# A change to a kernel

A Trainium2 kernel in Tile for eight cores. Each change is traced through the code before it is run; then its result is given, and at the end why.

## The inputs

From the reference program:

~~~python
D_MODEL = 1024
BATCH = 1
SEQ = 1024
DEPTH = 1
D_FF = 2816
POOL_WIDTH = D_MODEL // 2
POOL_WINDOWS = (2, 4, 8, 16)
N_POOL_GROUPS = len(POOL_WINDOWS)
POOL_GROUP = POOL_WIDTH // N_POOL_GROUPS
N_SB_HEADS = 8
SB_HEAD_DIM = 64
SB_WIDTH = N_SB_HEADS * SB_HEAD_DIM
Q_BLOCK = 128
IN_WIDTH = POOL_WIDTH + 3 * SB_WIDTH + 2 * D_MODEL
RMS_EPS = 1e-6
kernel_name = "macaron_pool_stickbreaking_gated_hybrid"
_drawn_inputs = setup_float32
def setup_float32(seed: int = 0) -> dict:
    key = jax.random.key(0)
    ks = jax.random.split(key, 20)
    f32 = jnp.float32
    def w(k, shape, fan_in):
        return jax.random.normal(k, shape, f32) * (fan_in ** -0.5)
    def gain(k, shape):
        return 1.0 + 0.05 * jax.random.normal(k, shape, f32)
    L = DEPTH
    return {
        "x": jax.random.normal(ks[0], (BATCH, SEQ, D_MODEL), f32),
        "ffn1_norm": gain(ks[1], (L, D_MODEL)),
        "ffn1_w_gate_up": w(ks[2], (L, D_MODEL, 2 * D_FF), D_MODEL),
        "ffn1_w_down": w(ks[3], (L, D_FF, D_MODEL), D_FF),
        "mix_norm": gain(ks[4], (L, D_MODEL)),
        "w_in": w(ks[5], (L, D_MODEL, IN_WIDTH), D_MODEL),
        "pool_w_group": w(ks[6], (L, N_POOL_GROUPS, POOL_GROUP, POOL_GROUP), POOL_GROUP),
        "pool_scale": gain(ks[7], (L, POOL_WIDTH)),
        "w_branch_pool": w(ks[8], (L, POOL_WIDTH, D_MODEL), POOL_WIDTH),
        "w_branch_attn": w(ks[9], (L, SB_WIDTH, D_MODEL), SB_WIDTH),
        "w_out": w(ks[10], (L, D_MODEL, D_MODEL), D_MODEL),
        "ffn2_norm": gain(ks[11], (L, D_MODEL)),
        "ffn2_w_gate_up": w(ks[12], (L, D_MODEL, 2 * D_FF), D_MODEL),
        "ffn2_w_down": w(ks[13], (L, D_FF, D_MODEL), D_FF),
        "final_norm": gain(ks[14], (D_MODEL,)),
    }
def setup_float32(seed=0):
    import zlib
    import numpy as np
    out = dict(_drawn_inputs(seed))
    spreads = {}
    factors = {'pool_scale': 2.817, 'ffn2_norm': 3.247}
    for name, (base, spread) in spreads.items():
        noise = np.random.default_rng([zlib.crc32(name.encode()), seed]).standard_normal(out[name].shape)
        drawn = base * np.exp(spread * noise) if base else spread * noise
        out[name] = __import__('jax').numpy.asarray(drawn.astype(out[name].dtype))
    for name, factor in factors.items():
        out[name] = (out[name] * factor).astype(out[name].dtype)
    return out
def setup_inputs():
    return {k: jnp.asarray(v).astype(jnp.bfloat16) for k, v in setup_float32(0).items()}
~~~

## The kernel

This version passes the check below.

~~~python
import contextlib
import ml_dtypes
import numpy as np
import concourse.bass as bass
from concourse import mybir
from concourse.libnrt import PhysicalAddress, get_dma_mask_from_physical, logical_to_physical_core_id
BF = mybir.dt.bfloat16
F32 = mybir.dt.float32
ACT = mybir.ActivationFunctionType
ALU = mybir.AluOpType
P = 128
EPS = 1e-6
FF = 1408
CH = [(0, 512), (512, 512), (1024, 384)]
WINDOWS = (2, 4, 8, 16)
def input_shard_spec():
    return {
        "x": (None, ("core_a", "core_b"), None),
        "ffn1_w_down": (None, "hbm", None),
        "ffn2_w_down": (None, "hbm", None),
    }
def _consts():
    i = np.arange(P)
    ident = np.eye(P, dtype=np.float32)
    negt = -(i[:, None] >= i[None, :]).astype(np.float32)
    negone = -np.ones((P, P), np.float32)
    strict = (i[:, None] < i[None, :])
    mask01 = strict.astype(np.float32)
    maskadd = np.where(strict, 0.0, -1e30).astype(np.float32)
    sq = np.concatenate([ident, negt, negone, mask01, maskadd], axis=1)
    band = np.zeros((8, P, 4, P), np.float32)
    halo = np.zeros((8, 16, 4, P), np.float32)
    for r in range(8):
        for g, w in enumerate(WINDOWS):
            for s in range(P):
                pos = r * P + s
                cnt = min(pos + 1, w)
                for d in range(w):
                    if pos - d < 0:
                        break
                    if s - d >= 0:
                        band[r, s - d, g, s] += 1.0 / cnt
                    else:
                        halo[r, 16 + s - d, g, s] += 1.0 / cnt
                band[r, s, g, s] -= 1.0
    bf = ml_dtypes.bfloat16
    return sq.astype(bf), band.reshape(8, P, 512).astype(bf), halo.reshape(8, 16, 512).astype(bf)
def _peer(arm, rank):
    me = arm.logical % 8
    node = arm.node_id_4
    src = logical_to_physical_core_id(arm.logical, node)
    dst = logical_to_physical_core_id(arm.logical - me + rank, node)
    pa = PhysicalAddress.from_phys(dst)
    return pa, get_dma_mask_from_physical(src, dst)
def _fan(arm, per=2):
    me = arm.logical % 8
    taken, out = 0, {}
    order = sorted(range(8), key=lambda r: bin(_peer(arm, r)[1]).count("1"))
    for r in order:
        pa, mask = _peer(arm, r)
        free = mask & ~taken
        es = [e for e in range(16) if free >> e & 1][:per]
        assert len(es) == per
        m = sum(1 << e for e in es)
        taken |= m
        out[r] = (pa, m)
    return out
def kernel(tc, ins, outs):
    nc = tc.nc
    E = mybir.EngineType
    sq_np, band_np, halo_np = _consts()
    sq_d = nc.inline_tensor(sq_np, name="csq")
    band_d = nc.inline_tensor(band_np, name="cband")
    halo_d = nc.inline_tensor(halo_np, name="chalo")
    out = outs[0]
    ORDERED = {E.PE, E.SP, E.Pool}
    es = contextlib.ExitStack()
    with es:
        cp = es.enter_context(tc.sbuf_pool(name="cp", bufs=1))
        wp = es.enter_context(tc.sbuf_pool(name="wp", bufs=12))
        rp = es.enter_context(tc.sbuf_pool(name="rp", bufs=8))
        sb = es.enter_context(tc.sbuf_pool(name="sb", bufs=2))
        ps = es.enter_context(tc.psum_pool(name="ps", bufs=2))
        def mm_tile(name):
            return ps.tile([P, 512], F32, name=name, tag="mm", bufs=4)
        def tr_tile(name):
            return ps.tile([P, 8, P], BF, name=name, tag="tr", bufs=2)
        def acc_tile(name):
            return ps.tile([P, 512], F32, name=name, tag="acc", bufs=2)
        rx1 = cp.tile([P, 1024], BF, name="rx1")
        qkr = cp.tile([P, 8, 256], BF, name="qkr")
        vr = cp.tile([P, 8, P], BF, name="vr")
        hal = cp.tile([P, 512], BF, name="hal")
        otr = cp.tile([P, 4, P], BF, name="otr")
        u2 = cp.tile([P, 2, 8, P], BF, name="u2")
        r2p = cp.tile([P, 1], F32, name="r2p")
        rx2 = cp.tile([P, 1024], BF, name="rx2")
        every = cp.tile([P, 7, 1024], BF, name="every")
        csq = cp.tile([P, 5, P], BF, name="csq_s")
        ident, negt, negone, mask01, maskadd = (csq[:, k, :] for k in range(5))
        sq_v = sq_d[:, :].rearrange("p (a b) -> p a b", a=5)
        xs = [rp.tile([P, 1024], BF, name=f"xs{t}", tag="t2") for t in range(2)]
        nc.scalar.dma_start(out=csq[:, 0:1, :], in_=sq_v[:, 0:1, :])
        nc.sync.dma_start(out=xs[0][:], in_=ins["x"][0, 0:P, :])
        nc.scalar.dma_start(out=xs[1][:], in_=ins["x"][0, P:2 * P, :])
        grow = cp.tile([28, P], BF, name="grow")
        nc.scalar.dma_start(out=grow[0:8, :], in_=ins["ffn1_norm"][0].rearrange("(a p) -> a p", p=P))
        pid = nc.sync.partition_id()
        j = pid % 2
        neghalf = cp.tile([P, 2], F32, name="neghalf")
        nc.gpsimd.memset(neghalf[:], -0.5)
        warm = cp.tile([P, 1], F32, name="warm")
        nc.scalar.activation(warm[:], neghalf[:, 0:1], ACT.Silu)
        nc.vector.memset(qkr[64:P, :, :], 0.0)
        nc.vector.memset(vr[:, :, 64:P], 0.0)
        nc.vector.memset(hal[:], 0.0)
        S_RX1, S_QK, S_V, S_HAL, S_OT, S_U2, S_R2, S_RX2, S_OUT = range(9)
        cc = es.enter_context(tc.collective(
            replica_groups=[list(range(8))],
            shared_outs=[t[:] for t in (rx1, qkr, vr, hal, otr, u2, r2p, rx2, every)],
            sems=S_OUT + 7,
        ))
        es.enter_context(tc.manual_schedule(engines=ORDERED))
        jt = nc.tensor.partition_id() % 2
        def after(dma, *sources):
            for s in sources:
                tc.add_manual_dep(dma.ins, s.ins.name, mybir.DependencyInfo(
                    mybir.DependencyClass.Sync, mybir.DependencyReason.DATA), reason="load behind an exchange")
        def load_gu(n, c, which, pieces=1):
            o, w = CH[c]
            t = wp.tile([P, 8, w], BF, name=f"w{which}{c}_{n}", tag="w")
            col = j * FF + (2 * FF if which == "u" else 0) + o
            src = ins[f"ffn{n}_w_gate_up"][0, :, bass.ds(col, w)].rearrange("(k p) n -> p k n", p=P)
            s = 8 // pieces
            d = [nc.sync.dma_start(out=t[:, a * s:a * s + s, :], in_=src[:, a * s:a * s + s, :]) for a in range(pieces)]
            return t, d[0]
        def load_rows(name, ap, a, b):
            t = wp.tile([P, b - a, 1024], BF, name=name, tag="w")
            d = nc.sync.dma_start(out=t[:], in_=ap.rearrange("(k p) n -> p k n", p=P)[:, a:b, :])
            return t, d
        def load_in(nm, o):
            t = wp.tile([P, 8, 512], BF, name=f"win_{nm}", tag="w")
            d = nc.sync.dma_start(out=t[:], in_=ins["w_in"][0].rearrange("(k p) n -> p k n", p=P)[:, :, o:o + 512])
            return t, d
        DN = ((0, 4), (4, 8), (8, 11))
        wgu, wd = {1: [], 2: []}, {1: [], 2: []}
        wgu[1].append((load_gu(1, 0, "g", 4)[0], load_gu(1, 0, "u", 4)[0]))
        wgu[1].append((load_gu(1, 1, "g", 2)[0], load_gu(1, 1, "u", 2)[0]))
        for a, nm in ((1, "mix_norm"), (2, "ffn2_norm")):
            nc.sync.dma_start(out=grow[8 * a:8 * a + 8, :], in_=ins[nm][0].rearrange("(a p) -> a p", p=P))
        nc.sync.dma_start(out=grow[24:28, :], in_=ins["pool_scale"][0].rearrange("(a p) -> a p", p=P))
        nc.sync.dma_start(out=csq[:, 1:5, :], in_=sq_v[:, 1:5, :])
        xo = cp.tile([P, 1024], BF, name="xo")
        nc.sync.dma_start(out=xo[:], in_=ins["x"][0, bass.ds(j * P, P), :])
        band = cp.tile([P, 4, P], BF, name="band")
        nc.sync.dma_start(out=band[:], in_=band_d[bass.ds(pid, 1), :, :].rearrange("o p (g s) -> (o p) g s", g=4))
        halo = cp.tile([P, 4, P], BF, name="halo")
        nc.vector.memset(halo[:], 0.0)
        nc.sync.dma_start(out=halo[0:16, :, :], in_=halo_d[bass.ds(pid, 1), :, :].rearrange("o p (g s) -> (o p) g s", g=4))
        wgr = cp.tile([P, 4, P], BF, name="wgr")
        nc.sync.dma_start(out=wgr[:], in_=ins["pool_w_group"][0].rearrange("g c d -> c g d"))
        wgu[1].append((load_gu(1, 2, "g")[0], load_gu(1, 2, "u")[0]))
        for a, b in DN:
            wd[1].append(load_rows(f"wd{a}_1", ins["ffn1_w_down"][0], a, b)[0])
        win = {}
        win["k"] = load_in("k", 1024)[0]
        win["q"] = load_in("q", 512)[0]
        mark = cp.tile([P, 8], F32, name="mark")
        marks = []
        def send(fn, engines=(E.Pool,)):
            for arm in tc.SwitchCoreId(list(engines), n=256):
                fn(arm)
            if E.SP not in engines:
                n = len(marks)
                marks.append(nc.gpsimd.memset(mark[:, n:n + 1], 0.0))
                return marks[-1]
        def to_pair(arm, dst, src, sem, one=False):
            pa, mask = _peer(arm, (arm.logical % 8) ^ 1)
            cc.remote_dma(dst, src, remote_sem=cc.sems[sem], pid=pa.pnc, routing_id=pa.rid, dma_engine_mask=1 if one else mask)
        gT = cp.tile([P, 28], F32, name="gT")
        id32 = cp.tile([P, P], F32, name="id32")
        nc.vector.tensor_copy(id32[:], ident)
        class Rms:
            def __init__(self, name):
                self.ss = sb.tile([P, 4], F32, name="ss")
                self.name, self.n, self.ms = name, 0, None
            def add(self, hb, lo, hi):
                junk = sb.tile([P, 512], BF, name="junk", bufs=1)
                nc.scalar.activation(junk[:, 0:hi - lo], hb[:, lo:hi], ACT.Square, scale=1.0 / 32.0, accum_out=self.ss[:, self.n:self.n + 1])
                ms = sb.tile([P, 1], F32, name="ms", bufs=4)
                if self.ms is None:
                    nc.vector.tensor_scalar(ms[:], self.ss[:, 0:1], EPS, None, op0=ALU.add)
                else:
                    nc.vector.tensor_tensor(ms[:], self.ms[:], self.ss[:, self.n:self.n + 1], op=ALU.add)
                self.n += 1
                self.ms = ms
            def done(self):
                r = cp.tile([P, 1], F32, name=self.name)
                nc.gpsimd.tensor_tensor(r[:], self.ms[:], neghalf[:, 0:1], op=ALU.pow)
                return r
        def spread(r, out):
            a = acc_tile("rb")
            nc.tensor.matmul(a[:, 0:P], lhsT=r[:, 0:1].to_broadcast([P, P]), rhs=id32[:], start=True, stop=True)
            nc.scalar.copy(out, a[:, 0:P])
        class Flip:
            def __init__(self, hb, g0, uT):
                self.hb, self.g0, self.uT = hb, g0, uT
                self.tp = {}
            def pe(self, *groups):
                for ks in groups:
                    tp = tr_tile("tp")
                    for i, k in enumerate(ks):
                        nc.tensor.transpose(tp[:, i, :], self.hb[:, k * P:(k + 1) * P], ident)
                        self.tp[k] = (tp, i)
            def act(self, ks):
                for k in ks:
                    tp, i = self.tp[k]
                    nc.scalar.activation(self.uT[:, k, :], tp[:, i, :], ACT.Copy, scale=gT[:, self.g0 + k:self.g0 + k + 1])
            def dve(self, ks):
                tp, i = self.tp[ks[0]]
                a, n = ks[0], len(ks)
                g = gT[:, self.g0 + a:self.g0 + a + n].unsqueeze(2).to_broadcast([P, n, P])
                nc.vector.tensor_tensor(self.uT[:, a:a + n, :], tp[:, i:i + n, :], g, op=ALU.mult)
        class Ffn:
            def __init__(self, n, uT, rb):
                self.n, self.uT, self.rb = n, uT, rb
                self.hT = sb.tile([P, 11, 2, P], BF, name="hT", tag="wide", bufs=1)
            def bank(self):
                return mm_tile("gu")
            def mm(self, bank, which, c, b, ks, ts=slice(0, 2), joint=False):
                w = wgu[self.n][c][which]
                out = bank[:].rearrange("p (w t n) -> p w t n", w=2, t=2)[:, which, ts, :]
                for k in ks:
                    nc.tensor.matmul(out, lhsT=w[:, k, b * P:(b + 1) * P], rhs=self.uT[:, ts, k, :],
                                     start=k == 0 and not (joint and which), stop=k == 7 and not (joint and not which), skip_group_check=joint)
            def finish(self, bank, c, b, ts=slice(0, 2)):
                n = ts.stop - ts.start
                t = sb.tile([P, 2, 2, P], F32, name="gut")
                v = bank[:].rearrange("p (w t n) -> p w t n", w=2, t=2)
                for w in range(2) if n == 2 else (slice(0, 2),):
                    if n == 2:
                        nc.vector.tensor_tensor(t[:, w, :, :], v[:, w, :, :], self.rb[:], op=ALU.mult)
                    else:
                        i = ts.start
                        nc.vector.tensor_tensor(t[:, :, i, :], v[:, :, i, :], self.rb[:, i, :].unsqueeze(1).to_broadcast([P, 2, P]), op=ALU.mult)
                s = sb.tile([P, 2, P], BF, name="silu")
                nc.scalar.activation(s[:, ts, :], t[:, 0, ts, :], ACT.Silu)
                nc.vector.tensor_tensor(self.hT[:, CH[c][0] // P + b, ts, :], s[:, ts, :], t[:, 1, ts, :], op=ALU.mult)
            def chunk(self, c):
                for b in range(CH[c][1] // P):
                    k = self.bank()
                    self.mm(k, 0, c, b, range(8))
                    self.mm(k, 1, c, b, range(8))
                    self.finish(k, c, b)
            def down(self, slot, acc, lo, hi, ks):
                for k in ks:
                    if isinstance(slot, int):
                        w = self.hT[:, k, slot, :]
                    else:
                        w = self.hT[:, k, bass.ds(slot, 1), :].rearrange("p o n -> p (o n)")
                    nc.tensor.matmul(acc, lhsT=w, rhs=wd[self.n][k // 4][:, k % 4, lo:hi], start=k == 0, stop=k == 10)
            def partial(self, slot, rx, sem, resid):
                acc = [acc_tile("dacc") for _ in range(2)]
                tx = rp.tile([P, 1024], BF, name=f"tx{self.n}", tag="t2")
                self.down(slot, acc[0][:], 0, 512, range(11))
                nc.scalar.copy(tx[:, 0:512], acc[0][:])
                self.down(slot, acc[1][:], 512, 1024, range(11))
                nc.vector.tensor_copy(tx[:, 512:1024], acc[1][:])
                sent = send(lambda arm: to_pair(arm, rx[:], tx[:], sem))
                cc.wait_inc(cc.sems[sem], 16, acquire=[rx[:]])
                t = sb.tile([P, 1024], F32, name="resid", tag="mid", bufs=1)
                for n in range(2):
                    s = slice(n * 512, n * 512 + 512)
                    nc.vector.scalar_tensor_tensor(t[:, s], rx[:, s], 0.5, resid[:, s], op0=ALU.mult, op1=ALU.add)
                return t, sent
        def half_add(h, acc, t, lo, hi):
            nc.vector.scalar_tensor_tensor(h[:, lo:hi], acc, 0.5, t[:, lo:hi], op0=ALU.mult, op1=ALU.add)
        xT = sb.tile([P, 2, 8, P], BF, name="xT", tag="mid", bufs=1)
        fx = [Flip(xs[t], 0, xT[:, t]) for t in range(2)]
        gps = acc_tile("gps")
        nc.tensor.matmul(gps[:, 0:8], lhsT=grow[0:8, :], rhs=ident[0:8, 0:8], start=True, stop=True)
        nc.vector.tensor_copy(gT[:, 0:8], gps[:, 0:8])
        F1 = Ffn(1, xT, None)
        b0 = [F1.bank() for _ in range(4)]
        fx[0].pe(range(0, 4), range(4, 8))
        fx[0].dve((0, 1))
        fx[0].dve((2, 3))
        fx[0].act(range(4, 8))
        fx[1].pe(range(0, 4), range(4, 8))
        fx[1].dve((0, 1))
        fx[1].dve((2, 3))
        fx[1].act(range(4, 8))
        for k in range(8):
            for b in range(4):
                F1.mm(b0[b], 0, 0, b, (k,))
        rb1 = cp.tile([P, 2, P], F32, name="rb1")
        rq = [Rms("r1a"), Rms("r1b")]
        for t in range(2):
            rq[t].add(xs[t], 0, 512)
            rq[t].add(xs[t], 512, 1024)
            spread(rq[t].done(), rb1[:, t, :])
        F1.rb = rb1
        for b in range(4):
            F1.mm(b0[b], 1, 0, b, range(8))
            F1.finish(b0[b], 0, b)
        F1.chunk(1)
        gps = acc_tile("gps")
        nc.tensor.matmul(gps[:, 0:28], lhsT=grow[:], rhs=ident[0:28, 0:28], start=True, stop=True)
        nc.vector.tensor_copy(gT[:, 8:28], gps[:, 8:28])
        F1.chunk(2)
        t1, sent = F1.partial(1 - jt, rx1, S_RX1, xo)
        win["x"], d = load_in("x", 0)
        after(d, sent)
        win["v"] = load_in("v", 1536)[0]
        win["g0"] = load_in("g0", 2048)[0]
        h1 = cp.tile([P, 1024], BF, name="h1")
        ao = [acc_tile("dacc") for _ in range(2)]
        F1.down(jt, ao[0][:], 0, 512, range(11))
        half_add(h1, ao[0][:], t1, 0, 512)
        uT = rp.tile([P, 8, P], BF, name="uT", tag="t2")
        f1 = Flip(h1, 8, uT)
        rm = Rms("rmix")
        F1.down(jt, ao[1][:], 512, 1024, range(8))
        f1.pe((0, 1), (2, 3))
        f1.dve((0, 1))
        f1.act((2, 3))
        rm.add(h1, 0, 512)
        F1.down(jt, ao[1][:], 512, 1024, range(8, 11))
        def turned(bank, nm, b, ks):
            for k in ks:
                nc.tensor.matmul(bank[:, b * P:(b + 1) * P], lhsT=win[nm][:, k, b * P:(b + 1) * P], rhs=uT[:, k, :],
                                 start=k == 0 and b == 0, stop=k == 7 and b == 3, skip_group_check=True)
        def turned4(bank, nm, ks):
            for b in range(4):
                turned(bank, nm, b, ks)
        def quad(bank):
            return bank[:].rearrange("p (b n) -> p b n", b=4)
        kp, qp = mm_tile("p_k"), mm_tile("p_q")
        turned4(kp, "k", range(4))
        half_add(h1, ao[1][:, 0:256], t1, 512, 768)
        half_add(h1, ao[1][:, 256:512], t1, 768, 1024)
        f1.pe((4, 5), (6, 7))
        f1.dve((4, 5))
        f1.act((6, 7))
        rm.add(h1, 512, 1024)
        r1 = rm.done()
        turned4(qp, "q", range(4))
        turned4(kp, "k", range(4, 8))
        R1 = cp.tile([P, P], F32, name="R1")
        spread(r1, R1[:])
        R1b = R1[:].unsqueeze(1).to_broadcast([P, 4, P])
        qks = rp.tile([P, 4, 2, P], BF, name="qks", tag="t2")
        nc.vector.tensor_tensor(qks[:, :, 1, :], quad(kp), R1b, op=ALU.mult)
        turned4(qp, "q", range(4, 8))
        nc.vector.scalar_tensor_tensor(qks[:, :, 0, :], quad(qp), 0.125, R1b, op0=ALU.mult, op1=ALU.mult)
        def fan_out(arm, src, dst, sem):
            tr = []
            for h, (pa, m) in _fan(arm).items():
                tr.append(bass.RemoteDMATransfer(
                    dma_engine_mask=m, srcs=[src(h)],
                    dsts=[bass.Dst(dst, rid=pa.rid, pnc=pa.pnc, write_sem=cc.sems[sem].sem)], alu_op=0))
            cc.remote_dma_fused(tr)
        qk_sent = send(lambda arm: fan_out(
            arm, lambda h: qks[(h % 2) * 64:(h % 2) * 64 + 64, h // 2, :, :], qkr[0:64, arm.logical % 8, :], S_QK))
        win["g1"], d = load_in("g1", 2560)
        after(d, qk_sent)
        def rows(nm):
            a = mm_tile(f"p_{nm}")
            for k in range(8):
                nc.tensor.matmul(a[:], lhsT=uT[:, k, :], rhs=win[nm][:, k, :], start=k == 0, stop=k == 7)
            return a
        xpp = rows("x")
        xrow = cp.tile([P, 512], BF, name="xrow")
        nc.vector.tensor_scalar(xrow[:], xpp[:], r1[:, 0:1], None, op0=ALU.mult)
        vp = rows("v")
        vrow = cp.tile([P, 512], BF, name="vrow")
        nc.scalar.activation(vrow[:], vp[:], ACT.Copy, scale=r1[:, 0:1])
        def halo_v(arm):
            pa, mask = _peer(arm, (arm.logical + 1) % 8)
            m = sum(1 << e for e in [e for e in range(16) if mask >> e & 1][:4])
            cc.remote_dma(hal[0:16, :], xrow[112:128, :], remote_sem=cc.sems[S_HAL], pid=pa.pnc, routing_id=pa.rid, dma_engine_mask=m)
            fan_out(arm, lambda h: vrow[:, h * 64:(h + 1) * 64], vr[:, arm.logical % 8, 0:64], S_V)
        v_sent = send(halo_v)
        cc.wait_inc(cc.sems[S_QK], 16, acquire=[qkr[:]])
        cc.wait_inc(cc.sems[S_HAL], 4, acquire=[hal[:]])
        cc.wait_inc(cc.sems[S_V], 16, acquire=[vr[:]])
        wbp, d = load_rows("wbp", ins["w_branch_pool"][0], 0, 4)
        after(d, v_sent)
        win["g2"] = load_in("g2", 3072)[0]
        win["g3"] = load_in("g3", 3584)[0]
        wba, _ = load_rows("wba", ins["w_branch_attn"][0], 0, 4)
        wo = [load_rows("wo0", ins["w_out"][0], 0, 4)[0]]
        th = cp.tile([P, 16, P], BF, name="th")
        def gate(gi):
            a = mm_tile("gl")
            turned4(a, f"g{gi}", range(8))
            t = sb.tile([P, 4, P], F32, name="glr")
            nc.vector.tensor_tensor(t[:], quad(a), R1b, op=ALU.mult)
            nc.scalar.activation(th[:, 4 * gi:4 * gi + 4, :], t[:], ACT.Tanh, scale=0.5)
        gate(0)
        gate(1)
        sp_all = sb.tile([P, 36, P], BF, name="sp", tag="wide", bufs=1)
        ssum_all = sb.tile([P, 28, P], BF, name="ssum", tag="mid", bufs=1)
        sp, ssum = [], []
        for jj in range(8):
            o = jj * (17 - jj) // 2
            sp.append(sp_all[:, o:o + 8 - jj, :])
            o -= jj
            ssum.append(ssum_all[:, o:o + 7 - jj, :])
        def first_pass(jj):
            for lo, hi in ((4, 8), (0, 4)):
                a0 = max(lo, jj)
                if a0 >= hi:
                    continue
                n = hi - a0
                z = mm_tile("z")
                nc.tensor.matmul(z[:, :n * P], lhsT=qkr[:, jj, P:2 * P], rhs=qkr[:, a0:hi, 0:P], start=True, stop=True)
                nc.scalar.activation(sp[jj][:, a0 - jj:hi - jj, :], z[:, :n * P].rearrange("p (a b) -> p a b", b=P), ACT.Softplus)
            nc.vector.tensor_tensor(sp[jj][:, 0, :], sp[jj][:, 0, :], mask01, op=ALU.mult)
            if jj > 0:
                if jj < 7:
                    nc.vector.tensor_tensor(ssum[jj - 1][:, 1:, :], sp[jj][:, 1:, :], ssum[jj][:], op=ALU.add)
                nc.vector.tensor_copy(ssum[jj - 1][:, 0, :], sp[jj][:, 0, :])
        mpT = rp.tile([P, 8, P], BF, name="mpT", tag="t2")
        def branch(a, w, src, n):
            for b in range(4):
                c = (4 * n + b) * P
                for k in range(4):
                    nc.tensor.matmul(a[:, b * P:(b + 1) * P], lhsT=w[:, k, c:c + P], rhs=src[:, k, :], start=k == 0, stop=k == 3)
        def pool_out(n):
            a = acc_tile("yb")
            branch(a, wbp, y2T, n)
            s = slice(4 * n, 4 * n + 4)
            nc.vector.scalar_tensor_tensor(mpT[:, s, :], th[:, s, :], 1.0, quad(a), op0=ALU.add, op1=ALU.mult)
        first_pass(7)
        first_pass(6)
        first_pass(5)
        yp = acc_tile("yp")
        for g in range(4):
            cs = slice(g * P, (g + 1) * P)
            nc.tensor.matmul(yp[:, cs], lhsT=xrow[:, cs], rhs=band[:, g, :], start=True, stop=False)
            nc.tensor.matmul(yp[:, cs], lhsT=hal[:, cs], rhs=halo[:, g, :], start=False, stop=True)
        ypT = cp.tile([P, 512], BF, name="ypT")
        nc.vector.tensor_copy(ypT[:], yp[:])
        first_pass(4)
        y2 = acc_tile("y2")
        for g in range(4):
            cs = slice(g * P, (g + 1) * P)
            nc.tensor.matmul(y2[:, cs], lhsT=wgr[:, g, :], rhs=ypT[:, cs], start=True, stop=True)
        y2T = cp.tile([P, 4, P], BF, name="y2T")
        nc.vector.tensor_tensor(y2T[:], quad(y2), gT[:, 24:28].unsqueeze(2).to_broadcast([P, 4, P]), op=ALU.mult)
        first_pass(3)
        pool_out(0)
        for jj in (2, 1, 0):
            first_pass(jj)
        oS = rp.tile([64, 1024], BF, name="oS", tag="t2")
        oacc = {4: acc_tile("oacc"), 0: acc_tile("oacc")}
        units = [(4, jj) for jj in (4, 5, 6, 7, 3, 2, 1, 0)] + [(0, jj) for jj in (0, 1, 2, 3)]
        late = []
        def values(lo, jj, at, n):
            hi = lo + 4
            first, last = (4, 0) if lo else (0, 3)
            nc.tensor.matmul(oacc[lo][:, (4 - n) * P:512], lhsT=vr[:, jj, :], rhs=at[:, :n * P], start=jj == first, stop=jj == last, skip_group_check=True)
            if jj == last:
                nc.vector.tensor_copy(oS[:, lo * P:hi * P], oacc[lo][0:64, :])
        for lo, jj in units:
            hi = lo + 4
            a0 = max(lo, jj)
            n = hi - a0
            L = mm_tile("L")
            nc.tensor.matmul(L[:, :n * P], lhsT=qkr[:, jj, P:2 * P], rhs=qkr[:, a0:hi, 0:P], start=True, stop=False)
            if a0 == jj:
                nc.tensor.matmul(L[:, 0:P], lhsT=ident, rhs=maskadd, start=False, stop=False)
            s0 = max(a0, jj + 1)
            if s0 < hi:
                nc.tensor.matmul(L[:, (s0 - a0) * P:n * P], lhsT=negone, rhs=ssum[jj][:, s0 - jj - 1:hi - jj - 1, :], start=False, stop=False)
            nc.tensor.matmul(L[:, :n * P], lhsT=negt, rhs=sp[jj][:, a0 - jj:hi - jj, :], start=False, stop=True)
            at = sb.tile([P, 512], BF, name="at", bufs=4)
            nc.scalar.activation(at[:, :n * P], L[:, :n * P], ACT.Exp)
            late.append((lo, jj, at, n))
            if (lo, jj) == (4, 6):
                pool_out(1)
            if len(late) > 2:
                values(*late.pop(0))
        while late:
            values(*late.pop(0))
        back_sent = send(lambda arm: fan_out(
            arm, lambda h: oS[:, h * P:(h + 1) * P], otr[(arm.logical % 2) * 64:(arm.logical % 2) * 64 + 64, arm.logical % 8 // 2, :], S_OT))
        cc.wait_inc(cc.sems[S_OT], 16, acquire=[otr[:]])
        t, d = load_rows("wo1", ins["w_out"][0], 4, 8)
        after(d, back_sent)
        wo.append(t)
        wgu[2].append((load_gu(2, 0, "g")[0], load_gu(2, 0, "u")[0]))
        gfin = cp.tile([P, 1024], BF, name="gfin")
        gate(2)
        mT = rp.tile([P, 8, P], BF, name="mT", tag="t2")
        oa = [acc_tile("oa") for _ in range(2)]
        def merge(n):
            a = mm_tile("ya")
            branch(a, wba, otr, n)
            s = slice(4 * n, 4 * n + 4)
            ms_ = sb.tile([P, 4, P], BF, name="ms_")
            nc.vector.scalar_tensor_tensor(ms_[:], th[:, 8 + 4 * n:12 + 4 * n, :], 1.0, quad(a), op0=ALU.add, op1=ALU.mult)
            nc.vector.tensor_tensor(mT[:, s, :], mpT[:, s, :], ms_[:], op=ALU.add)
        def out_part(n, ks):
            for k in ks:
                nc.tensor.matmul(oa[n][:], lhsT=mT[:, k, :], rhs=wo[k // 4][:, k % 4, n * 512:(n + 1) * 512], start=k == 0, stop=k == 7)
        merge(0)
        gate(3)
        merge(1)
        out_part(0, range(4))
        out_part(1, range(4))
        h2 = cp.tile([P, 1024], BF, name="h2")
        f2 = Flip(h2, 16, u2[:, 1])
        r2m = Rms("r2o")
        def half2(lo, hi):
            half_add(h2, oa[lo // 512][:, lo % 512:(hi - 1) % 512 + 1], h1, lo, hi)
        out_part(0, range(4, 8))
        half2(0, 512)
        out_part(1, range(4, 7))
        f2.pe((0, 1), (2, 3))
        f2.dve((0, 1))
        f2.act((2, 3))
        out_part(1, range(7, 8))
        r2m.add(h2, 0, 512)
        half2(512, 768)
        half2(768, 1024)
        rb2 = cp.tile([P, 2, P], F32, name="rb2")
        F2 = Ffn(2, u2, rb2)
        own, peer = slice(1, 2), slice(0, 1)
        b0 = [F2.bank() for _ in range(4)]
        for b in range(4):
            F2.mm(b0[b], 0, 0, b, range(4), own, joint=True)
        f2.pe((4, 5), (6, 7))
        f2.dve((4, 5))
        f2.act((6, 7))
        r2m.add(h2, 512, 1024)
        r2 = r2m.done()
        for b in range(4):
            F2.mm(b0[b], 1, 0, b, range(4), own, joint=True)
        for b in range(4):
            F2.mm(b0[b], 0, 0, b, range(4, 8), own, joint=True)
        spread(r2, rb2[:, 1, :])
        for b in range(4):
            F2.mm(b0[b], 1, 0, b, range(4, 8), own, joint=True)
        def u2_send(arm):
            to_pair(arm, u2[:, 0], u2[:, 1], S_U2)
            to_pair(arm, r2p[:], r2[:], S_R2, one=True)
        u2_sent = send(u2_send)
        cc.wait_inc(cc.sems[S_U2], 16, acquire=[u2[:, 0]])
        cc.wait_inc(cc.sems[S_R2], 1, acquire=[r2p[:]])
        t, d = load_gu(2, 1, "g")
        after(d, u2_sent)
        wgu[2].append((t, load_gu(2, 1, "u")[0]))
        wgu[2].append((load_gu(2, 2, "g")[0], load_gu(2, 2, "u")[0]))
        for a, b in DN:
            wd[2].append(load_rows(f"wd{a}_2", ins["ffn2_w_down"][0], a, b)[0])
        nc.sync.dma_start(out=gfin[:], in_=ins["final_norm"].rearrange("(o n) -> o n", o=1).to_broadcast([P, 1024]))
        for b in range(4):
            F2.finish(b0[b], 0, b, own)
            F2.mm(b0[b], 0, 0, b, range(8), peer)
            F2.mm(b0[b], 1, 0, b, range(8), peer)
            if b == 0:
                spread(r2p, rb2[:, 0, :])
        for b in range(4):
            F2.finish(b0[b], 0, b, peer)
        F2.chunk(1)
        F2.chunk(2)
        t2, _ = F2.partial(0, rx2, S_RX2, h2)
        h3 = sb.tile([P, 1024], F32, name="h3", bufs=1)
        hg = cp.tile([P, 1024], BF, name="hg")
        ao = [acc_tile("dacc"), acc_tile("dacc"), mm_tile("dacc3")]
        rf = Rms("r3")
        ranges = ((0, 512), (512, 832), (832, 1024))
        for i, (lo, hi) in enumerate(ranges):
            a = ao[i][:, 0:hi - lo]
            F2.down(1, a, lo, hi, range(11))
            half_add(h3, a, t2, lo, hi)
            if i < 2:
                rf.add(h3, lo, hi)
        lo, hi = ranges[2]
        ms = sb.tile([P, 1], F32, name="msf")
        junk2 = sb.tile([P, 192], F32, name="junk2", bufs=1)
        nc.vector.tensor_tensor_reduce(out=junk2[:], in0=h3[:, lo:hi], in1=h3[:, lo:hi], scale=1.0 / 1024.0, scalar=rf.ms[:, 0:1],
                                       op0=ALU.mult, op1=ALU.add, accum_out=ms[:])
        rf.ms = ms
        r3 = rf.done()
        for lo, hi in ranges:
            nc.vector.tensor_tensor(hg[:, lo:hi], h3[:, lo:hi], gfin[:, lo:hi], op=ALU.mult)
        fin = rp.tile([P, 1024], BF, name="fin", tag="t2")
        nc.vector.tensor_scalar(fin[:], hg[:], r3[:, 0:1], None, op0=ALU.mult)
        def gather(arm):
            me = arm.logical % 8
            if me:
                pa, mask = _peer(arm, 0)
                cc.remote_dma(every[:, me - 1, :], fin[:], remote_sem=cc.sems[S_OUT + me - 1], pid=pa.pnc, routing_id=pa.rid, dma_engine_mask=mask)
                return
            rows = out[0].rearrange("(r p) n -> r p n", p=P)
            nc.sync.dma_start(out=rows[0], in_=fin[:])
            for r in range(1, 8):
                n = bin(get_dma_mask_from_physical(
                    logical_to_physical_core_id(arm.logical + r, arm.node_id_4),
                    logical_to_physical_core_id(arm.logical, arm.node_id_4))).count("1")
                cc.wait_inc(cc.sems[S_OUT + r - 1], n, acquire=[every[:, r - 1, :]])
                nc.sync.dma_start(out=rows[r], in_=every[:, r - 1, :])
        send(gather, engines=(E.Pool, E.SP))
~~~

## The check

Each version is built for the chip and then run in the instruction-level simulator with its race detector on. The run must end, and the outputs must be finite and agree with the reference within bounds. A version can fail by a data race, a semaphore race, a deadlock, NaN or inf, wrong values, a read of memory that it has not written, or a refusal by the build. The simulator fills memory that was never written with NaN and refuses most reads of bytes that still belong to an earlier tile. Tile gives a tile its slot at its first write; tiles of one tag take their slots in the order in which the code first writes them, while other ready work may be reordered; a deadlock over slots is found when the kernel is built.

## Change 1, to the kernel above

~~~diff
--- before.py
+++ after.py
@@ -73,7 +73,7 @@
     band_d = nc.inline_tensor(band_np, name="cband")
     halo_d = nc.inline_tensor(halo_np, name="chalo")
     out = outs[0]
-    ORDERED = {E.PE, E.SP, E.Pool}
+    ORDERED = {E.PE, E.SP, E.Pool, E.Activation}
     es = contextlib.ExitStack()
     with es:
         cp = es.enter_context(tc.sbuf_pool(name="cp", bufs=1))
@@ -96,6 +96,7 @@
         r2p = cp.tile([P, 1], F32, name="r2p")
         rx2 = cp.tile([P, 1024], BF, name="rx2")
         every = cp.tile([P, 7, 1024], BF, name="every")
+        jt = nc.tensor.partition_id() % 2
         csq = cp.tile([P, 5, P], BF, name="csq_s")
         ident, negt, negone, mask01, maskadd = (csq[:, k, :] for k in range(5))
         sq_v = sq_d[:, :].rearrange("p (a b) -> p a b", a=5)
@@ -111,17 +112,19 @@
         nc.gpsimd.memset(neghalf[:], -0.5)
         warm = cp.tile([P, 1], F32, name="warm")
         nc.scalar.activation(warm[:], neghalf[:, 0:1], ACT.Silu)
+        halo = cp.tile([P, 4, P], BF, name="halo")
+        nc.vector.memset(halo[:], 0.0)
+        nc.vector.memset(hal[:], 0.0)
         nc.vector.memset(qkr[64:P, :, :], 0.0)
         nc.vector.memset(vr[:, :, 64:P], 0.0)
-        nc.vector.memset(hal[:], 0.0)
         S_RX1, S_QK, S_V, S_HAL, S_OT, S_U2, S_R2, S_RX2, S_OUT = range(9)
         cc = es.enter_context(tc.collective(
             replica_groups=[list(range(8))],
             shared_outs=[t[:] for t in (rx1, qkr, vr, hal, otr, u2, r2p, rx2, every)],
             sems=S_OUT + 7,
         ))
-        es.enter_context(tc.manual_schedule(engines=ORDERED))
-        jt = nc.tensor.partition_id() % 2
+        order = contextlib.ExitStack()
+        order.enter_context(tc.manual_schedule(engines=ORDERED))
         def after(dma, *sources):
             for s in sources:
                 tc.add_manual_dep(dma.ins, s.ins.name, mybir.DependencyInfo(
@@ -146,6 +149,10 @@
         wgu, wd = {1: [], 2: []}, {1: [], 2: []}
         wgu[1].append((load_gu(1, 0, "g", 4)[0], load_gu(1, 0, "u", 4)[0]))
         wgu[1].append((load_gu(1, 1, "g", 2)[0], load_gu(1, 1, "u", 2)[0]))
+        wgu[1].append((load_gu(1, 2, "g")[0], load_gu(1, 2, "u")[0]))
+        for a, b in DN:
+            wd[1].append(load_rows(f"wd{a}_1", ins["ffn1_w_down"][0], a, b)[0])
+        win = {}
         for a, nm in ((1, "mix_norm"), (2, "ffn2_norm")):
             nc.sync.dma_start(out=grow[8 * a:8 * a + 8, :], in_=ins[nm][0].rearrange("(a p) -> a p", p=P))
         nc.sync.dma_start(out=grow[24:28, :], in_=ins["pool_scale"][0].rearrange("(a p) -> a p", p=P))
@@ -154,17 +161,10 @@
         nc.sync.dma_start(out=xo[:], in_=ins["x"][0, bass.ds(j * P, P), :])
         band = cp.tile([P, 4, P], BF, name="band")
         nc.sync.dma_start(out=band[:], in_=band_d[bass.ds(pid, 1), :, :].rearrange("o p (g s) -> (o p) g s", g=4))
-        halo = cp.tile([P, 4, P], BF, name="halo")
-        nc.vector.memset(halo[:], 0.0)
         nc.sync.dma_start(out=halo[0:16, :, :], in_=halo_d[bass.ds(pid, 1), :, :].rearrange("o p (g s) -> (o p) g s", g=4))
         wgr = cp.tile([P, 4, P], BF, name="wgr")
         nc.sync.dma_start(out=wgr[:], in_=ins["pool_w_group"][0].rearrange("g c d -> c g d"))
-        wgu[1].append((load_gu(1, 2, "g")[0], load_gu(1, 2, "u")[0]))
-        for a, b in DN:
-            wd[1].append(load_rows(f"wd{a}_1", ins["ffn1_w_down"][0], a, b)[0])
-        win = {}
         win["k"] = load_in("k", 1024)[0]
-        win["q"] = load_in("q", 512)[0]
         mark = cp.tile([P, 8], F32, name="mark")
         marks = []
         def send(fn, engines=(E.Pool,)):
@@ -187,14 +187,19 @@
             def add(self, hb, lo, hi):
                 junk = sb.tile([P, 512], BF, name="junk", bufs=1)
                 nc.scalar.activation(junk[:, 0:hi - lo], hb[:, lo:hi], ACT.Square, scale=1.0 / 32.0, accum_out=self.ss[:, self.n:self.n + 1])
-                ms = sb.tile([P, 1], F32, name="ms", bufs=4)
+                self.n += 1
+            def sum(self):
+                for i in range(self.n):
+                    ms = sb.tile([P, 1], F32, name="ms", bufs=4)
+                    if i == 0:
+                        nc.vector.tensor_scalar(ms[:], self.ss[:, 0:1], EPS, None, op0=ALU.add)
+                    else:
+                        nc.vector.tensor_tensor(ms[:], self.ms[:], self.ss[:, i:i + 1], op=ALU.add)
+                    self.ms = ms
+                return self.ms
+            def done(self):
                 if self.ms is None:
-                    nc.vector.tensor_scalar(ms[:], self.ss[:, 0:1], EPS, None, op0=ALU.add)
-                else:
-                    nc.vector.tensor_tensor(ms[:], self.ms[:], self.ss[:, self.n:self.n + 1], op=ALU.add)
-                self.n += 1
-                self.ms = ms
-            def done(self):
+                    self.sum()
                 r = cp.tile([P, 1], F32, name=self.name)
                 nc.gpsimd.tensor_tensor(r[:], self.ms[:], neghalf[:, 0:1], op=ALU.pow)
                 return r
@@ -246,6 +251,17 @@
                 s = sb.tile([P, 2, P], BF, name="silu")
                 nc.scalar.activation(s[:, ts, :], t[:, 0, ts, :], ACT.Silu)
                 nc.vector.tensor_tensor(self.hT[:, CH[c][0] // P + b, ts, :], s[:, ts, :], t[:, 1, ts, :], op=ALU.mult)
+            def gates(self, c):
+                n = CH[c][1] // P
+                banks = [self.bank() for _ in range(n)]
+                for k in range(8):
+                    for b in range(n):
+                        self.mm(banks[b], 0, c, b, (k,))
+                return banks
+            def ups(self, c, banks):
+                for b, bank in enumerate(banks):
+                    self.mm(bank, 1, c, b, range(8))
+                    self.finish(bank, c, b)
             def chunk(self, c):
                 for b in range(CH[c][1] // P):
                     k = self.bank()
@@ -277,22 +293,25 @@
             nc.vector.scalar_tensor_tensor(h[:, lo:hi], acc, 0.5, t[:, lo:hi], op0=ALU.mult, op1=ALU.add)
         xT = sb.tile([P, 2, 8, P], BF, name="xT", tag="mid", bufs=1)
         fx = [Flip(xs[t], 0, xT[:, t]) for t in range(2)]
+        busy = mm_tile("busy")
+        def warm_up(n):
+            for _ in range(n):
+                nc.tensor.matmul(busy[:], lhsT=halo[:, 0, :], rhs=halo[:], start=True, stop=True)
+        warm_up(5)
         gps = acc_tile("gps")
         nc.tensor.matmul(gps[:, 0:8], lhsT=grow[0:8, :], rhs=ident[0:8, 0:8], start=True, stop=True)
         nc.vector.tensor_copy(gT[:, 0:8], gps[:, 0:8])
         F1 = Ffn(1, xT, None)
-        b0 = [F1.bank() for _ in range(4)]
         fx[0].pe(range(0, 4), range(4, 8))
         fx[0].dve((0, 1))
         fx[0].dve((2, 3))
         fx[0].act(range(4, 8))
+        warm_up(2)
         fx[1].pe(range(0, 4), range(4, 8))
         fx[1].dve((0, 1))
         fx[1].dve((2, 3))
         fx[1].act(range(4, 8))
-        for k in range(8):
-            for b in range(4):
-                F1.mm(b0[b], 0, 0, b, (k,))
+        b0 = F1.gates(0)
         rb1 = cp.tile([P, 2, P], F32, name="rb1")
         rq = [Rms("r1a"), Rms("r1b")]
         for t in range(2):
@@ -300,17 +319,17 @@
             rq[t].add(xs[t], 512, 1024)
             spread(rq[t].done(), rb1[:, t, :])
         F1.rb = rb1
-        for b in range(4):
-            F1.mm(b0[b], 1, 0, b, range(8))
-            F1.finish(b0[b], 0, b)
-        F1.chunk(1)
+        F1.ups(0, b0)
+        F1.ups(1, F1.gates(1))
+        b2 = F1.gates(2)
         gps = acc_tile("gps")
         nc.tensor.matmul(gps[:, 0:28], lhsT=grow[:], rhs=ident[0:28, 0:28], start=True, stop=True)
         nc.vector.tensor_copy(gT[:, 8:28], gps[:, 8:28])
-        F1.chunk(2)
+        F1.ups(2, b2)
         t1, sent = F1.partial(1 - jt, rx1, S_RX1, xo)
-        win["x"], d = load_in("x", 0)
+        win["q"], d = load_in("q", 512)
         after(d, sent)
+        win["x"] = load_in("x", 0)[0]
         win["v"] = load_in("v", 1536)[0]
         win["g0"] = load_in("g0", 2048)[0]
         h1 = cp.tile([P, 1024], BF, name="h1")
@@ -389,16 +408,17 @@
         win["g2"] = load_in("g2", 3072)[0]
         win["g3"] = load_in("g3", 3584)[0]
         wba, _ = load_rows("wba", ins["w_branch_attn"][0], 0, 4)
-        wo = [load_rows("wo0", ins["w_out"][0], 0, 4)[0]]
+        wo = [load_rows(f"wo{a}", ins["w_out"][0], 4 * a, 4 * a + 4)[0] for a in range(2)]
         th = cp.tile([P, 16, P], BF, name="th")
-        def gate(gi):
+        glr = {}
+        def logits(gi):
             a = mm_tile("gl")
             turned4(a, f"g{gi}", range(8))
-            t = sb.tile([P, 4, P], F32, name="glr")
-            nc.vector.tensor_tensor(t[:], quad(a), R1b, op=ALU.mult)
-            nc.scalar.activation(th[:, 4 * gi:4 * gi + 4, :], t[:], ACT.Tanh, scale=0.5)
-        gate(0)
-        gate(1)
+            glr[gi] = sb.tile([P, 4, P], F32, name="glr", bufs=3)
+            nc.vector.tensor_tensor(glr[gi][:], quad(a), R1b, op=ALU.mult)
+        def gate(gi):
+            nc.scalar.activation(th[:, 4 * gi:4 * gi + 4, :], glr[gi][:], ACT.Tanh, scale=0.5)
+        logits(0)
         sp_all = sb.tile([P, 36, P], BF, name="sp", tag="wide", bufs=1)
         ssum_all = sb.tile([P, 28, P], BF, name="ssum", tag="mid", bufs=1)
         sp, ssum = [], []
@@ -427,11 +447,13 @@
                 c = (4 * n + b) * P
                 for k in range(4):
                     nc.tensor.matmul(a[:, b * P:(b + 1) * P], lhsT=w[:, k, c:c + P], rhs=src[:, k, :], start=k == 0, stop=k == 3)
+        yb = {}
         def pool_out(n):
-            a = acc_tile("yb")
-            branch(a, wbp, y2T, n)
+            yb[n] = acc_tile("yb")
+            branch(yb[n], wbp, y2T, n)
+        def pool_gated(n):
             s = slice(4 * n, 4 * n + 4)
-            nc.vector.scalar_tensor_tensor(mpT[:, s, :], th[:, s, :], 1.0, quad(a), op0=ALU.add, op1=ALU.mult)
+            nc.vector.scalar_tensor_tensor(mpT[:, s, :], th[:, s, :], 1.0, quad(yb[n]), op0=ALU.add, op1=ALU.mult)
         first_pass(7)
         first_pass(6)
         first_pass(5)
@@ -443,16 +465,17 @@
         ypT = cp.tile([P, 512], BF, name="ypT")
         nc.vector.tensor_copy(ypT[:], yp[:])
         first_pass(4)
+        first_pass(3)
+        logits(1)
+        first_pass(2)
         y2 = acc_tile("y2")
         for g in range(4):
             cs = slice(g * P, (g + 1) * P)
             nc.tensor.matmul(y2[:, cs], lhsT=wgr[:, g, :], rhs=ypT[:, cs], start=True, stop=True)
         y2T = cp.tile([P, 4, P], BF, name="y2T")
         nc.vector.tensor_tensor(y2T[:], quad(y2), gT[:, 24:28].unsqueeze(2).to_broadcast([P, 4, P]), op=ALU.mult)
-        first_pass(3)
-        pool_out(0)
-        for jj in (2, 1, 0):
-            first_pass(jj)
+        first_pass(1)
+        first_pass(0)
         oS = rp.tile([64, 1024], BF, name="oS", tag="t2")
         oacc = {4: acc_tile("oacc"), 0: acc_tile("oacc")}
         units = [(4, jj) for jj in (4, 5, 6, 7, 3, 2, 1, 0)] + [(0, jj) for jj in (0, 1, 2, 3)]
@@ -478,8 +501,6 @@
             at = sb.tile([P, 512], BF, name="at", bufs=4)
             nc.scalar.activation(at[:, :n * P], L[:, :n * P], ACT.Exp)
             late.append((lo, jj, at, n))
-            if (lo, jj) == (4, 6):
-                pool_out(1)
             if len(late) > 2:
                 values(*late.pop(0))
         while late:
@@ -487,14 +508,18 @@
         back_sent = send(lambda arm: fan_out(
             arm, lambda h: oS[:, h * P:(h + 1) * P], otr[(arm.logical % 2) * 64:(arm.logical % 2) * 64 + 64, arm.logical % 8 // 2, :], S_OT))
         cc.wait_inc(cc.sems[S_OT], 16, acquire=[otr[:]])
-        t, d = load_rows("wo1", ins["w_out"][0], 4, 8)
+        t, d = load_gu(2, 0, "g")
         after(d, back_sent)
-        wo.append(t)
-        wgu[2].append((load_gu(2, 0, "g")[0], load_gu(2, 0, "u")[0]))
+        wgu[2].append((t, load_gu(2, 0, "u")[0]))
+        wgu[2].append((load_gu(2, 1, "g")[0], load_gu(2, 1, "u")[0]))
         gfin = cp.tile([P, 1024], BF, name="gfin")
+        gate(0)
+        gate(1)
+        logits(2)
+        pool_out(0)
+        pool_gated(0)
         gate(2)
         mT = rp.tile([P, 8, P], BF, name="mT", tag="t2")
-        oa = [acc_tile("oa") for _ in range(2)]
         def merge(n):
             a = mm_tile("ya")
             branch(a, wba, otr, n)
@@ -506,8 +531,12 @@
             for k in ks:
                 nc.tensor.matmul(oa[n][:], lhsT=mT[:, k, :], rhs=wo[k // 4][:, k % 4, n * 512:(n + 1) * 512], start=k == 0, stop=k == 7)
         merge(0)
+        logits(3)
+        pool_out(1)
+        pool_gated(1)
         gate(3)
         merge(1)
+        oa = [acc_tile("oa") for _ in range(2)]
         out_part(0, range(4))
         out_part(1, range(4))
         h2 = cp.tile([P, 1024], BF, name="h2")
@@ -516,12 +545,15 @@
         def half2(lo, hi):
             half_add(h2, oa[lo // 512][:, lo % 512:(hi - 1) % 512 + 1], h1, lo, hi)
         out_part(0, range(4, 8))
-        half2(0, 512)
-        out_part(1, range(4, 7))
-        f2.pe((0, 1), (2, 3))
-        f2.dve((0, 1))
-        f2.act((2, 3))
-        out_part(1, range(7, 8))
+        half2(0, 256)
+        half2(256, 512)
+        out_part(1, range(4, 6))
+        f2.pe((0, 1))
+        f2.act((0, 1))
+        out_part(1, (6,))
+        f2.pe((2, 3))
+        f2.dve((2, 3))
+        out_part(1, (7,))
         r2m.add(h2, 0, 512)
         half2(512, 768)
         half2(768, 1024)
@@ -549,10 +581,9 @@
         u2_sent = send(u2_send)
         cc.wait_inc(cc.sems[S_U2], 16, acquire=[u2[:, 0]])
         cc.wait_inc(cc.sems[S_R2], 1, acquire=[r2p[:]])
-        t, d = load_gu(2, 1, "g")
+        t, d = load_gu(2, 2, "g")
         after(d, u2_sent)
-        wgu[2].append((t, load_gu(2, 1, "u")[0]))
-        wgu[2].append((load_gu(2, 2, "g")[0], load_gu(2, 2, "u")[0]))
+        wgu[2].append((t, load_gu(2, 2, "u")[0]))
         for a, b in DN:
             wd[2].append(load_rows(f"wd{a}_2", ins["ffn2_w_down"][0], a, b)[0])
         nc.sync.dma_start(out=gfin[:], in_=ins["final_norm"].rearrange("(o n) -> o n", o=1).to_broadcast([P, 1024]))
@@ -567,17 +598,24 @@
         F2.chunk(1)
         F2.chunk(2)
         t2, _ = F2.partial(0, rx2, S_RX2, h2)
+        order.close()
+        order.enter_context(tc.manual_schedule(engines=ORDERED | {E.DVE}))
         h3 = sb.tile([P, 1024], F32, name="h3", bufs=1)
         hg = cp.tile([P, 1024], BF, name="hg")
         ao = [acc_tile("dacc"), acc_tile("dacc"), mm_tile("dacc3")]
         rf = Rms("r3")
         ranges = ((0, 512), (512, 832), (832, 1024))
+        def with_gain(lo, hi):
+            nc.vector.tensor_tensor(hg[:, lo:hi], h3[:, lo:hi], gfin[:, lo:hi], op=ALU.mult)
         for i, (lo, hi) in enumerate(ranges):
             a = ao[i][:, 0:hi - lo]
             F2.down(1, a, lo, hi, range(11))
+            if i == 2:
+                rf.sum()
             half_add(h3, a, t2, lo, hi)
             if i < 2:
                 rf.add(h3, lo, hi)
+                with_gain(lo, hi)
         lo, hi = ranges[2]
         ms = sb.tile([P, 1], F32, name="msf")
         junk2 = sb.tile([P, 192], F32, name="junk2", bufs=1)
@@ -585,8 +623,7 @@
                                        op0=ALU.mult, op1=ALU.add, accum_out=ms[:])
         rf.ms = ms
         r3 = rf.done()
-        for lo, hi in ranges:
-            nc.vector.tensor_tensor(hg[:, lo:hi], h3[:, lo:hi], gfin[:, lo:hi], op=ALU.mult)
+        with_gain(lo, hi)
         fin = rp.tile([P, 1024], BF, name="fin", tag="t2")
         nc.vector.tensor_scalar(fin[:], hg[:], r3[:, 0:1], None, op0=ALU.mult)
         def gather(arm):
@@ -604,3 +641,4 @@
                 cc.wait_inc(cc.sems[S_OUT + r - 1], n, acquire=[every[:, r - 1, :]])
                 nc.sync.dma_start(out=rows[r], in_=every[:, r - 1, :])
         send(gather, engines=(E.Pool, E.SP))
+        order.close()
~~~

### Trace

1. Hunks in order.
- `ORDERED` gains `E.Activation`. `jt` moves ahead of the collective.
- The `halo` tile and its memset move up. The `hal`, `qkr` and `vr` memsets are reordered. `manual_schedule` goes on its own stack `order`.
- Loads (tag "w"): chunk 2 and `wd` of FFN1 go earlier. "q" goes behind the first exchange.
- `Rms`: the `ms` chain moves from `add` to `sum`/`done`.
- `Ffn.gates` and `ups` are new. `busy` (tag "mm") and `warm_up` read `halo`. FFN1 is rewritten on these.
- "wo1" loads with "wo0". `gate` splits into `logits` and `gate`, and "glr" gets `bufs=3`. `pool_out` splits off `pool_gated`. The gates and pooling move past attention, and the `oa` tiles move later.
- `half2` and the `f2` groups are re-cut. FFN2 loads shift by one chunk.
- In the tail DVE becomes ordered, `rf.sum()` is explicit, and `with_gain` is interleaved.

2. SBUF, since "glr" grows by 2048 B per partition. Fixed pool `cp`: the large tiles (`rx1` 2048, `qkr` 4096, `every` 14336, `th` 4096, `hg` 2048 and the rest) add to 56832, and the small ones padded to 32 B add 416, giving 57248. `wp` is 12 × 8192 = 98304. `rp` is 8 × 2048 = 16384. `sb`: ss 64, junk 1024, ms 128, mid 7168, wide 9216, gut 4096, silu 1024, glr 6144, at 4096, ms_ 2048, msf 64, h3 4096, junk2 768, together 39936. The total is 211872. The Trainium skill's SBUF page gives about 208 KiB usable, so about 1,000 B remain. It fits on the printed lines. PSUM stays at 4 + 2 + 2 = 8 banks.

3. `warm_up`: does it read unwritten bytes? `nc.vector.memset(halo[:], 0.0)` covers all 128 partitions, and the `halo[0:16]` DMA is also traced before the matmuls. The matmuls therefore wait for that load, which costs only time: the "w" loads ahead of it on SP are tiles 1 to 9 of 12 slots, so SP never stalls there for a slot. The output is [128,512] fp32, one bank, with bf16 operands, which is legal for PE.

4. Tag "mm" at the start: `busy` takes slot 0, `b0[0..2]` slots 1 to 3, and `b0[3]` needs slot 0. The last `busy` write is `warm_up(2)`, earlier on the same PE order than `F1.gates(0)`. No reader holds `busy`, so slot 0 returns.

5. `gates`/`ups`: could a start flag destroy a sum? In each bank the gate runs k=0..7 to its end, then up k=0 has `start`. As the Trainium skill's PSUM page says, a first matmul clears bits over the bank but not data, so the finished gate half stays. Gate groups advanced in turn sit in four different banks. `gates(1)` needs banks freed by `finish` of chunk 0, already emitted in `ups(0, b0)`. Chunk 2 uses three banks, before the `gps` matmul in an acc bank.

6. ACT in program order: is there a cycle with PE? At the start ACT has the `fx` copies, Square, Square, rb copy, twice. The rb copy needs PE's `spread`, behind `gates(0)`, which needs only the earlier `fx` copies. `spread` also needs the Pool pow, which needs `sum` on the unordered DVE and Squares already ahead. In FFN loops a Silu needs "silu" slot i−2, freed by a DVE multiply whose inputs precede it. In attention, Softplus and Exp follow their matmuls in the same order as PE. "at" has 4 slots; unit 4 needs `values` of unit 0, issued on PE at unit 2. No wait points forward.

7. `Rms`: `done` calls `sum` when `self.ms is None`, so `ss` columns 0 and 1 are both read after their adds. First trip: `ss[:,0]`+EPS; second: plus `ss[:,1]`. "ms" uses two tiles per norm in 4 slots. "ss" slot 0 is needed again by "rmix", after `rq[0].done()`. For "r3", n=2 at `rf.sum()` and the last range enters as the scalar seed of the reduce, so each element counts once.

8. Tag "w", SP order: 1–6 gate/up, 7–9 `wd`, 10 k, 11 q, 12 x, 13 v, 14 g0, 15 g1, 16 wbp, 17 g2, 18 g3, 19 wba, 20 wo0, 21 wo1. Does tile 21 wait on something behind it? It needs nine releases, exactly the nine FFN1 tiles, all consumed by `F1.down(jt, ...)`. q sits behind `sent`, which needs `tx`; `qk_sent` needs q and k, both loaded before the SP wait for g1. FFN2 tiles 22–25 take k, q, x, v; 26–30 take g0, g1, wbp, g2, g3, whose `logits(0..3)` and `pool_out(1)` precede `u2_sent`. `wgu[2]` is still appended in chunk order 0, 1, 2.

9. Deferred gating: is `th` or `mpT` read too soon? `gate(0)` and `gate(1)` write `th[0:8]` before `pool_gated(0)` and `(1)`. `gate(2)` and `pool_gated(0)` precede `merge(0)`; `gate(3)` and `pool_gated(1)` precede `merge(1)`. "glr" tile 3 reuses tile 0, read by `gate(0)` before `logits(3)`.

10. Tag "acc": yp, y2, oacc[4], oacc[0], yb[0], yb[1], oa[0], oa[1]. yb[0] waits for the `oS` copy of the upper half, yb[1] for the lower; oa[0] for `pool_gated(0)`, oa[1] for `pool_gated(1)`. All are traced before their successors, and moving `oa` after `merge(1)` keeps that order. Tag "t2" is now xs0, xs1, tx1, uT, qks, oS, mpT, mT: eight slots, then tx2 and fin reuse the two `xs`.

11. `f2`: `half2(0, 256)` gives columns 0:256 and `half2(256, 512)` gives 256:512. Transposes (0,1) read the first, (2,3) the second. `dve((2, 3))` takes `self.tp[2]`, index 0 of its own tile. `out_part(1, ...)` covers 0–3, 4–5, 6, 7, with stop at 7.

12. Tail with DVE ordered: half_add 0, gain 0, half_add 1, gain 1, two `ms` adds, half_add 2, reduce, gain 2, `fin`. The adds wait for ACT Squares on ranges 0 and 1, fed by earlier half_adds. `fin` waits for the Pool pow, fed by the reduce. `gfin` is loaded before. Reusing `order` after `close()` is valid Python; the scheduler's handling of a second region is not printed.

13. Shared buffers: `hal`, `qkr` and `vr` are still memset before `tc.collective`, with the same acquiring waits. No semaphore index or count changes.

14. No fault was found. The riskiest access is `th` in `pool_gated`, closed by `gate(0)` and `gate(1)` ahead of it. The remaining doubt is the SBUF margin of about 1,000 B and the second schedule region. A pass is forecast.

Verdict before the run: it passes the check (chance of passing: 85 in 100).

### Result

The version passed the check.

## Why change 1 passed

A near version failed with a data race:

~~~text
concourse.bass_interp.WorkerRaceCondition: Worker process crashed during simulation: 3 (exit code 1), 7 (exit code 1)
Worker 3 raised bass_rust.RaceCondition: Multi-core race on hal_112: prior op issued by core 2, current op issued by core 1 (detected on core 2)
WRITE(hal_112) without proper synchronization with prior op READ(hal_112) which is core 2 PE instruction #31, but this WRITE is only synchronized with core 2 PE instructions through #0.
Prior Instruction I-4692 :  PE Ldweights in=[dt.bfloat16@hal_112_set:[[512, 128], [1, 128]]] tile_size=(128, 128) tile_position=(0, 0)  layer=timed_kernel
[cut]
~~~

From that version to this one:

~~~diff
--- before.py
+++ after.py
@@ -113,9 +113,9 @@
         warm = cp.tile([P, 1], F32, name="warm")
         nc.scalar.activation(warm[:], neghalf[:, 0:1], ACT.Silu)
+        halo = cp.tile([P, 4, P], BF, name="halo")
+        nc.vector.memset(halo[:], 0.0)
         nc.vector.memset(hal[:], 0.0)
         nc.vector.memset(qkr[64:P, :, :], 0.0)
         nc.vector.memset(vr[:, :, 64:P], 0.0)
-        halo = cp.tile([P, 4, P], BF, name="halo")
-        nc.vector.memset(halo[:], 0.0)
         S_RX1, S_QK, S_V, S_HAL, S_OT, S_U2, S_R2, S_RX2, S_OUT = range(9)
         cc = es.enter_context(tc.collective(
@@ -297,5 +297,5 @@
         def warm_up(n):
             for _ in range(n):
-                nc.tensor.matmul(busy[:], lhsT=hal[:, 0:P], rhs=hal[:], start=True, stop=True)
+                nc.tensor.matmul(busy[:], lhsT=halo[:, 0, :], rhs=halo[:], start=True, stop=True)
         warm_up(5)
         gps = acc_tile("gps")
~~~

The place most easily broken is the new `warm_up`, a PE read inside the collective. `hal` is in `shared_outs`: in `halo_v` each core's neighbour writes `hal[0:16, :]`. The local `cc.wait_inc(cc.sems[S_HAL], 4, acquire=[hal[:]])` orders only this core's later accesses after that write. It cannot tell the sender that earlier local reads have ended.

The near version's `warm_up` read `hal`. Its message names core 1's WRITE against core 2's PE `Ldweights` on `hal_112`, with the write synchronized "only" through PE #0 while the read is #31. Core 1's sends up to and including `halo_v` wait for no count that core 2 sends behind its `warm_up` reads: `to_pair` joins core 1 with core 0, and nothing before the halo send waits for `S_QK`.

The passing line is `lhsT=halo[:, 0, :], rhs=halo[:]`. `halo` is private: only the local memset and the local `halo[0:16]` load write it, and no remote transfer names it. The memset of `hal` stays before `tc.collective`, and its matmul reads come after the acquire. The deciding rule comes from the message and the settled meaning of `cc.wait_inc`. In the near version the product went to `busy`, which nothing evacuates.

On a chip. No chip run of this version is shown, and a pass in the simulator leaves that open.

The trace in hindsight. The forecast was right. One clause of step 7 is reversed: the scalar seed of the last reduce is `rf.ms`, EPS plus the sums of the first two ranges, while the last range enters as `in0` and `in1`; the conclusion that each element counts once still holds. Step 3 came nearest the cause: it checked that `halo` is fully written, but did not ask whether a peer could write the tile that `warm_up` reads. Step 13 kept the `hal` memset ahead of `tc.collective` and the acquiring waits, which covers the rest. Step 14 named `th` as the riskiest access; the near version shows the operand of `warm_up` was riskier. The recount of step 2 agrees: 57248 + 98304 + 16384 + 39936 = 211872, leaving about 1,000 B. The result settles both open doubts of step 14: the space margin and the second schedule region opened after `order.close()`, whose handling was not printed.

To carry over. When filler work is added inside a collective, check that its operands are not in `shared_outs`: an acquire orders later local accesses after a peer's write, but does not hold that write back for earlier local reads.
